# A change to a kernel

A Trainium2 kernel in Tile. Each change is traced through the code before it is run; then its result is given, and at the end why.

## The inputs

From the reference program:

~~~python
D_MODEL = 1024
BATCH = 1
SEQ = 256
DEPTH = 2
GRID_W = 64
CTX_LEN = 256
HEAD_DIM = 64
N_HEADS_A = 8
N_KV_A = 2
N_HEADS_B = 8
N_KV_B = 2
BRANCH_WIDTH = 512
CONV_K = 3
WINDOW = 128
Q_BLOCK = 128
N_BRANCH = 3
N_EXPERTS = 16
EXPERT_HIDDEN = 1024
CAPACITY_FACTOR = 2
ROPE_BASE = 10000.0
EPS = 1e-6
NEG_INF = -1e30
KV_A = N_KV_A * HEAD_DIM
KV_B = N_KV_B * HEAD_DIM
KV_END = 2 * KV_A + 2 * KV_B
OFF_QA = KV_END
OFF_QB = OFF_QA + N_HEADS_A * HEAD_DIM
OFF_CONV = OFF_QB + N_HEADS_B * HEAD_DIM
OFF_GATE = OFF_CONV + 3 * BRANCH_WIDTH
PROJ_WIDTH = OFF_GATE + N_BRANCH * D_MODEL
kernel_name = "hybrid_parallel_gqa_window_shortconv_ecmoe_dit"
_drawn_inputs = setup_inputs
def setup_inputs(seed: int = 0) -> dict:
    key = jax.random.key(seed)
    ks = jax.random.split(key, 22)
    D = D_MODEL
    def nrm(k, shape, scale):
        return jax.random.normal(k, shape, jnp.float32) * scale
    return {
        "x": nrm(ks[0], (BATCH, SEQ, D), 1.0),
        "c": nrm(ks[1], (BATCH, D), 1.0),
        "ctx": nrm(ks[2], (BATCH, CTX_LEN, D), 1.0),
        "c_ctx": nrm(ks[3], (D,), 1.0),
        "w_ada": nrm(ks[4], (DEPTH, D, 6 * D), 0.5 * D ** -0.5),
        "b_ada": nrm(ks[5], (DEPTH, 6 * D), 0.02),
        "g_mix": 1.0 + nrm(ks[6], (DEPTH, D), 0.02),
        "g_ffn": 1.0 + nrm(ks[7], (DEPTH, D), 0.02),
        "w_in": nrm(ks[8], (DEPTH, D, PROJ_WIDTH), D ** -0.5),
        "qg_a": 1.0 + nrm(ks[9], (DEPTH, HEAD_DIM), 0.02),
        "kg_a": 1.0 + nrm(ks[10], (DEPTH, HEAD_DIM), 0.02),
        "qg_b": 1.0 + nrm(ks[11], (DEPTH, HEAD_DIM), 0.02),
        "kg_b": 1.0 + nrm(ks[12], (DEPTH, HEAD_DIM), 0.02),
        "sink_b": nrm(ks[13], (DEPTH, N_HEADS_B), 0.5),
        "conv_w": nrm(ks[14], (DEPTH, CONV_K, BRANCH_WIDTH), CONV_K ** -0.5),
        "w_branch": nrm(ks[15], (DEPTH, N_BRANCH, BRANCH_WIDTH, D), BRANCH_WIDTH ** -0.5),
        "w_out": nrm(ks[16], (DEPTH, D, D), D ** -0.5),
        "w_router": nrm(ks[17], (DEPTH, D, N_EXPERTS), D ** -0.5),
        "w_e_gate": nrm(ks[18], (DEPTH, N_EXPERTS, D, EXPERT_HIDDEN), D ** -0.5),
        "w_e_up": nrm(ks[19], (DEPTH, N_EXPERTS, D, EXPERT_HIDDEN), D ** -0.5),
        "w_e_down": nrm(ks[20], (DEPTH, N_EXPERTS, EXPERT_HIDDEN, D), EXPERT_HIDDEN ** -0.5),
    }
def setup_inputs(seed=0):
    import zlib
    import numpy as np
    out = dict(_drawn_inputs(seed))
    spreads = {}
    factors = {'ctx': 2.706,
     'g_mix': 4.532,
     'g_ffn': 6.314,
     'qg_a': 22.165,
     'kg_a': 23.655,
     'qg_b': 27.698,
     'kg_b': 31.77,
     'sink_b': 8.0}
    for name, (base, spread) in spreads.items():
        noise = np.random.default_rng([zlib.crc32(name.encode()), seed]).standard_normal(out[name].shape)
        drawn = base * np.exp(spread * noise) if base else spread * noise
        out[name] = __import__('jax').numpy.asarray(drawn.astype(out[name].dtype))
    for name, factor in factors.items():
        out[name] = (out[name] * factor).astype(out[name].dtype)
    return out
~~~

## The kernel

This version passes the check below. Parts that the changes do not touch are left out, as marked.

~~~python
from collections import deque
from contextlib import ExitStack
import concourse.bass as bass
import concourse.tile as tile
from concourse import mybir
from concourse._compat import with_exitstack
F32 = mybir.dt.float32
F32R = mybir.dt.float32r
I32 = mybir.dt.int32
AF = mybir.ActivationFunctionType
OP = mybir.AluOpType
AX = mybir.AxisListType
PSUM = bass.MemoryType.PSUM
D = 1024
SEQ = 256
DEPTH = 2
HD = 64
NH = 8
BW = 512
WINDOW = 128
NE = 16
HID = 1024
CAP = 32
EPS = 1e-6
NEG = -1e30
SLOTS = 21
TMP = 4
FILL = [1.5, 0.7]
ADA_AT = {(0, 8 + i): [a] for i, a in enumerate([(0, 6), (0, 7), (0, 8), (0, 9), (0, 4), (0, 5)])}
# ... lines 30 to 32 left out
LIMIT = [(8, 2, 13, 14, 10), (8, 6, 16, 17, 17)]
class Arena:
    def __init__(self, nc, pool, n):
        self.nc, self.pool = nc, pool
        self.free = deque(range(n))
        self.queue = deque()
        self.ready = {}
        self.cap = 0
        self.extra = {}
    def take(self, shape, dtype, name):
        i = self.free.popleft()
        return i, self.extra.get(i, self.pool).tile(shape, dtype, name=f"s{i}", tag=f"slot{i}")
    def give(self, i):
        self.free.append(i)
        self.pump()
    def load(self, key, shape, src, flat=None):
        self.queue.append((key, shape, src, flat))
    def _issue(self):
        key, shape, src, flat = self.queue.popleft()
        i, t = self.take(shape, F32, key)
        if flat:
            self.nc.sync.dma_start(out=t.rearrange(flat), in_=src)
            src = []
        for part, s in (src if isinstance(src, list) else [(slice(0, 128), src)]):
            self.nc.sync.dma_start(out=t[part], in_=s)
        self.ready[key] = (i, t)
    def pump(self):
        while self.queue and self.free and len(self.ready) < self.cap:
            self._issue()
    def limit(self, n):
        self.cap = n
        self.pump()
    def get(self, key):
        while key not in self.ready:
            self._issue()
        return self.ready[key][1]
    def done(self, key):
        self.give(self.ready.pop(key)[0])
@with_exitstack
def hybrid_kernel(ctx, tc, x, c, cx, c_ctx, w_ada, b_ada, g_mix, g_ffn, w_in, qg_a, kg_a, qg_b, kg_b, sink_b,
                  conv_w, w_branch, w_out, w_router, w_e_gate, w_e_up, w_e_down, rope, out):
    nc = tc.nc
    PE, ACT, DVE, POOL = nc.tensor, nc.scalar, nc.vector, nc.gpsimd
    const = ctx.enter_context(tc.tile_pool(name="const", bufs=1))
    big = ctx.enter_context(tc.tile_pool(name="big", bufs=1))
    psum = ctx.enter_context(tc.tile_pool(name="psum", bufs=1, space=PSUM))
    ar = Arena(nc, big, SLOTS)
    def pmm(shape, name="mm"):
        return psum.tile(shape, F32, name=name, tag="mm", bufs=4)
    def ptp(shape, name="tp"):
        return psum.tile(shape, F32, name=name, tag="tp", bufs=1)
    def ppo(shape, name="po"):
        return psum.tile(shape, F32, name=name, tag="po", bufs=1)
    def pss(shape, name="ps"):
        return psum.tile(shape, F32, name=name, tag="ps", bufs=1)
    def bcast(ap, n):
        return bass.AP(tensor=ap.tensor, offset=ap.offset, ap=[[0, 128], [1, n]])
    xs = {}
    def load_x(nm, src):
        ar.load(nm, [128, 2, D], src.rearrange("(t p) d -> p t d", p=128))
    load_x("x0", x[0])
    early = ExitStack()
    epool = early.enter_context(tc.tile_pool(name="early", bufs=1))
    vst = epool.tile([128, 128], F32, name="vst")
    cst = epool.tile([40, 128], F32, name="cst")
# ... lines 98 to 103 left out
    wst = epool.tile([24, 256], F32, name="wst")
# ... lines 105 to 107 left out
    def khalf(key, w, c0, halves=(0, 1)):
        for i in halves:
            ar.load((key, i), [128, 4, 512],
                    w[512 * i:512 * i + 512, c0:c0 + 512].rearrange("(k p) f -> p k f", p=128))
    def rows(key, w, q, parts):
        w = w[256 * q:256 * q + 256]
        if parts == 1:
            ar.load(key, [128, 2, D], w.rearrange("(p k) f -> p (k f)", k=2), "p k f -> p (k f)")
        else:
            w = w.rearrange("(p k) f -> p k f", k=2)
            ar.load(key, [128, 2, D], [((slice(0, 128), i), w[:, i]) for i in range(2)])
    def load_ada(l, cc):
        khalf(("ada", l, cc), w_ada[l], 512 * cc)
    def load_in(l, cc):
        khalf(("in", l, cc), w_in[l], 512 * cc)
    ada_at = dict(ADA_AT)
    def units(l):
        u = [("in", cc) for cc in (0, 1, 2, 4, 5, 3)]
        for b in (2, 0, 1):
            for h in range(2):
                u += [("in", 6 + 2 * b + h), ("br", b, h)]
        u += [("out", 0), ("out", 1)]
        return u
    def load_mixer(l):
        for i, u in enumerate(units(l)):
            if u[0] == "in" and i == 0:
                if l == 0:
                    for q in range(4):
# ... lines 136 to 165 left out
    def load_experts(l):
        def up(e, q):
            for nm, w in (("g", w_e_gate), ("u", w_e_up)):
                rows((nm, l, e, q), w[l, e], q, 2 if e == NE - 1 else 1)
        up(0, 0)
        for e in range(NE):
            parts = 2 if e == NE - 1 else 1
            for q in range(1, 4):
                up(e, q)
            if e + 1 < NE:
                up(e + 1, 0)
            if (l, e) != (DEPTH - 1, NE - 1):
                for q in range(4):
                    rows(("d", l, e, q), w_e_down[l, e], q, parts)
# ... lines 180 to 190 left out
    ip = epool.tile([128, 128], I32, name="ip")
    POOL.iota(ip, pattern=[[1, 128]], base=0, channel_multiplier=-1)
    ident = const.tile([128, 128], F32, name="ident")
    DVE.tensor_scalar(ident, ip, 0.0, None, op0=OP.is_equal)
    mask = const.tile([128, 2, 128], F32, name="mask")
    DVE.tensor_scalar(mask[:, 0], ip, 0.0, NEG, op0=OP.is_gt, op1=OP.mult)
    DVE.tensor_scalar(mask[:, 1], ip, 0.0, NEG, op0=OP.is_lt, op1=OP.mult)
    slots = const.tile([128, CAP], F32, name="slots")
    POOL.iota(slots, pattern=[[1, CAP]], base=1, channel_multiplier=0, allow_small_or_imprecise_dtypes=True)
    sel2 = const.tile([128, 32], F32, name="sel2")
    DVE.tensor_reduce(out=sel2, in_=ident.rearrange("p (j c) -> p c j", j=4), axis=AX.X, op=OP.add)
    sels = [sel2[:, s:s + 1].to_broadcast([128, 128]) for s in range(2)]
    magic = const.tile([128, 1], I32, name="magic")
    DVE.memset(magic, 0x5F3759E0)
    sact = const.tile([128, 8, 32], F32, name="sact")
    DVE.memset(sact, 0.0)
    wr = const.tile([128, 8, 32], F32, name="wr")
    DVE.memset(wr, 0.0)
    ropet = const.tile([128, 2, 2, HD], F32, name="ropet")
    gq = const.tile([128, 4, HD], F32, name="gq")
    nsink = const.tile([128, NH], F32, name="nsink")
    mod = const.tile([128, DEPTH, 4, 2, 8], F32, name="mod")
    stat = const.tile([128, 8, 32], F32, name="stat")
    nst = const.tile([128, 4, 4], F32, name="nst")
    junk = const.tile([128, 512], mybir.dt.bfloat16, name="junk")
    bw = const.tile([128, 2, NE], F32, name="bw")
    bwc = const.tile([32, 2], F32, name="bwc")
    vt = const.tile([128, 112], F32, name="vt")
    ct = const.tile([128, 40], F32, name="ct")
# ... lines 220 to 225 left out
    wt = const.tile([128, 24, 2], F32, name="wt")
# ... lines 227 to 230 left out
    th = epool.tile([128, 16], F32, name="th")
    ACT.activation(th, ct[:, 0:16], AF.Tanh, scale=0.5)
    DVE.tensor_scalar(th, th, 0.5, 0.5, op0=OP.mult, op1=OP.add)
    for s in range(2):
        DVE.tensor_tensor(out=sact[:, :, s], in0=ct[:, 8 * s:8 * s + 8], in1=th[:, 8 * s:8 * s + 8], op=OP.mult)
    early.close()
    def rsqrt(o, v, n):
        t = stat[:, 7, 0:n]
        u = stat[:, 6, 0:n].bitcast(I32)
        y = stat[:, 5, 0:n]
        DVE.tensor_scalar(u, v.bitcast(I32), 1, -1, op0=OP.arith_shift_right, op1=OP.bitwise_xor)
        DVE.tensor_tensor(out=y.bitcast(I32), in0=u, in1=magic.to_broadcast([128, n]), op=OP.add)
        for i in range(3):
            DVE.scalar_tensor_tensor(t, y, -0.5, y, op0=OP.mult, op1=OP.mult)
            DVE.tensor_tensor(out=t, in0=t, in1=v, op=OP.mult)
            DVE.scalar_tensor_tensor(o if i == 2 else y, t, 1.5, y, op0=OP.add, op1=OP.mult)
    gtt = {}
    rows_of = {}
    def ada_a(l, cc, alloc=pmm, keep=None):
        ps = alloc([128, 512], "ada")
        for i in range(2):
            w = ar.get((("ada", l, cc), i))
            for j in range(4):
                PE.matmul(ps[32 * j:32 * j + 32], sact[:, 4 * i + j, :], w[:, j, :], start=(i == 0), stop=(i == 1))
        rows = keep or const.tile([128, 512], F32, name="rows", tag="rows", bufs=1)
        ACT.activation(rows, ps, AF.Copy)
        rows_of[l, cc] = rows
        for i in range(2):
            ar.done((("ada", l, cc), i))
    def gt_tile(l, kind):
        if (l, kind) not in gtt:
            n = 2 if l == 0 else 1
            if n == 2:
                gtt[l, kind] = ar.take([128, 2, D], F32, "gt")
            else:
                if "gtx" not in gtt:
                    i, t = ar.take([128, 2, D], F32, "gtx")
                    gtt["gtx"] = [i, t, 0]
                i, t, k = gtt["gtx"]
# ... lines 270 to 275 left out
    def feats(k):
        return slice(256 * (k // 2) + k % 2, 256 * (k // 2) + 256, 2)
# ... lines 278 to 307 left out
    def ada_q(q, rows, ps):
# ... lines 309 to 316 left out
        for kind, o, r in parts:
            ACT.activation(r, o, AF.Copy)
            o = o[:, 0:4].rearrange("p (b s) -> p b s", b=2)
            for b in range(2):
# ... lines 321 to 327 left out
    def square(src, t, h):
        ACT.activation(junk, src(t)[:, 512 * h:512 * h + 512], AF.Square, scale=D ** -0.5,
                       accum_out=nst[:, h, t:t + 1])
    def inverse(a, b):
        DVE.scalar_tensor_tensor(nst[:, 2, a:b], nst[:, 0, a:b], EPS, nst[:, 1, a:b], op0=OP.add, op1=OP.add)
        rsqrt(nst[:, 3, a:b], nst[:, 2, a:b], b - a)
    def norm(src, dst, tiles):
        inverse(tiles[0], tiles[-1] + 1)
        for h in range(2):
            hs_ = slice(512 * h, 512 * h + 512)
            for t in tiles:
                if t % 2:
                    ACT.activation(dst(t)[:, hs_], src(t)[:, hs_], AF.Copy, scale=nst[:, 3, t:t + 1])
                else:
                    DVE.tensor_scalar(dst(t)[:, hs_], src(t)[:, hs_], nst[:, 3, t:t + 1], None, op0=OP.mult)
    def modulated(y, tiles, l, k, kd, o, alloc):
        ps = alloc([128, 512], "yT")
        for t in tiles:
            PE.transpose(ps[:, 128 * t:128 * t + 128], y(t)[:, 128 * k:128 * k + 128], ident)
        if 0 in tiles:
            ACT.activation(o[:, 0:256], ps[:, 0:256], AF.Identity, scale=mod[:, l, kd + 1, 0, k:k + 1],
                           bias=mod[:, l, kd, 0, k:k + 1])
        if 2 in tiles:
            DVE.tensor_scalar(o[:, 256:512], ps[:, 256:512], mod[:, l, kd + 1, 1, k:k + 1],
                              mod[:, l, kd, 1, k:k + 1], op0=OP.mult, op1=OP.add)
    filler = deque()
    cur = [0, 0]
    def fill(n=None):
        cur[1] += n or FILL[cur[0]]
        while cur[1] >= 1:
            cur[1] -= 1
            while filler:
                try:
                    next(filler[0])
                    break
                except StopIteration:
                    filler.popleft()
    def drain():
        while filler:
            fill(1)
    def mm3(ps, l, r, start, stop):
        (lh, ll), (rh, rl) = l, r
        PE.matmul(ps, lh, rh, start=start, stop=False)
        PE.matmul(ps, lh, rl, start=False, stop=False)
        PE.matmul(ps, ll, rh, start=False, stop=stop)
    def mixer(l, last):
        cur[0] = l
        NTOK = 256 if last else 512
        tiles = [0, 1] if last else [0, 1, 2, 3]
        mix = ExitStack()
        pool = mix.enter_context(tc.tile_pool(name=f"mix{l}", bufs=1))
        def tmp(name="tmp"):
            return pool.tile([128, 512], F32, name=name, tag="tmp", bufs=TMP)
        pieces = deque()
        split_q = deque()
        def plan(keys, n=4):
            for key in keys:
                for kk in range(n):
                    pieces.append((key, kk, kk == n - 1))
        def split_one():
            if not pieces:
                return
            key, kk, over = pieces.popleft()
            w = ar.get(key)
            hi = pool.tile([128, 512], F32R, name="wh", tag="wh", bufs=4)
            lo = pool.tile([128, 512], F32R, name="wl", tag="wl", bufs=4)
            ACT.activation(hi, w[:, kk, :], AF.Copy)
            DVE.tensor_tensor(out=lo, in0=w[:, kk, :], in1=hi.bitcast(F32), op=OP.subtract)
            split_q.append((hi, lo))
            if over:
                ar.done(key)
        def piece():
            while len(split_q) < 4 and pieces:
                split_one()
            return split_q.popleft()
# ... lines 403 to 409 left out
        def take_pair(name, n):
            if n == 512:
                a, b = ar.take([128, 4, n], F32R, name + "h"), ar.take([128, 4, n], F32R, name + "l")
                return [a[0], b[0]], a[1], b[1]
            i, t = ar.take([128, 2, 4, n], F32R, name)
            return [i], t[:, 0], t[:, 1]
        def split_to(hi, lo, src):
            ACT.activation(hi, src, AF.Copy)
            DVE.tensor_tensor(out=lo, in0=src, in1=hi.bitcast(F32), op=OP.subtract)
        identr = pool.tile([128, 128], F32R, name="identr")
        DVE.tensor_copy(identr, ident)
        gcs = pool.tile([128, 2, 2, 4, HD], F32, name="gcs")
# ... lines 422 to 424 left out
        else:
            xt, cxt = xs["x"][1], xs["c"][1]
            iy, yt = ar.take([128, 2, D], F32, "yx")
        src = lambda t: (xt if t < 2 else cxt)[:, t % 2, :]
        dst = lambda t: (yt if t < 2 else cxt)[:, t % 2, :]
        def first_norm(tl):
            for t in tl:
                for h in range(2):
                    square(src, t, h)
            norm(src, dst, tl)
# ... lines 435 to 439 left out
        for part in range(4):
            hs.append(ar.take([128, 8, 256] if last else [128, 4, 512], F32R, f"h{part}"))
        def hpart(i, k, a, b):
            if last:
                return hs[i + 2 * (a // 256)][1][:, k, a % 256:a % 256 + b - a]
            return hs[i + 2 * (k // 4)][1][:, k % 4, a:b]
        def hpair(k, a, b):
            return hpart(0, k, a, b), hpart(1, k, a, b)
        def h_block(k, alloc=pmm, streams=(0, 1)):
            hf = tmp("hf")
            modulated(dst, [t for t in range(4) if t // 2 in streams], l, k, 0, hf, alloc)
            for st in streams:
                a = 256 * st
                split_to(*hpair(k, a, a + 256), hf[:, a:a + 256])
        kv_ps = {}
        def kv_step(k):
            w = piece()
            for t in range(4):
                mm3(kv_ps[t], hpair(k, 128 * t, 128 * t + 128), w, k == 0, k == 7)
        if l == 0:
            kv_ps.update({t: pmm([128, 512], "pt") for t in range(4)})
            for q in range(4):
# ... lines 462 to 464 left out
                for st in range(2):
                    if q == 0 and st == 1:
                        cxt = ar.get("c0")
                        first_norm([2, 3])
                    for k in range(2 * q, 2 * q + 2):
                        h_block(k, (ptp, ppo)[k % 2], [st])
                        if q < 2 and st == 0:
                            split_one()
            ar.done("x0")
            ar.done("c0")
        else:
# ... lines 476 to 479 left out
            for a in ada_at.get((0, "end"), ()):
                ada_a(*a, pss)
                ada_b(*a)
            ar.give(iy)
            ar.give(xs.pop("c")[0])
            kv_ps.update({t: pmm([128, 512], "pt") for t in range(4)})
        def tok_chunk(tl, evac):
            ps = {t: pmm([128, 512], "pt") for t in tl}
            for k in range(8):
                w = piece()
                for t in tl:
                    mm3(ps[t], hpair(k, 128 * t, 128 * t + 128), w, k == 0, k == 7)
                    fill()
            for t in tl:
                evac(t, ps[t])
        def feat_chunk(nk, rhs, evac):
            ps = [pmm([128, NTOK], "pf") for _ in range(4)]
            for k in range(nk):
                wh, wl = piece()
                for b in range(4):
                    s = slice(128 * b, 128 * b + 128)
                    mm3(ps[b], (wh[:, s], wl[:, s]), rhs(k), k == 0, k == nk - 1)
                    fill()
            for b in range(4):
                evac(b, ps[b])
        unit = [0]
        def ada_step():
            for a in ada_at.get((l, unit[0]), ()):
                ada_a(*a)
                ada_b(*a)
            unit[0] += 1
# ... lines 511 to 516 left out
        for i in range(4):
            q.dma_start(out=wr[:, 2 * i:2 * i + 2, 0:NE],
                        in_=w_router[l, 256 * i:256 * i + 256].rearrange("(p k) e -> p k e", k=2))
        for t in range(2):
# ... lines 521 to 528 left out
        ar.limit(LIMIT[l][1])
        ikT = [ar.take([128, 4, 512], F32R, f"k{i}") for i in range(2)]
        iv = ar.take([128, 2048], F32, "v")
        kT, v = [a[1] for a in ikT], iv[1][:, 0:1024].rearrange("p (t f) -> p t f", t=4)
        P = iv[1][:, 1024:2048].rearrange("p (a k) -> p a k", a=2)
        iraw = [ar.take([128, 4, 512], F32, f"raw{b}") for b in range(2)]
        def evac_kv(t, ps):
            raw = iraw[0][1]
            ACT.activation(raw[:, t, :], ps, AF.Copy)
        def prep_kv():
            raw = iraw[0][1]
            ss = stat[:, 3, 0:16]
            rk = raw.rearrange("p t (b c) -> p t b c", b=2)
            for t in range(4):
# ... lines 543 to 549 left out
            DVE.tensor_scalar(ss, ss, 1.0 / HD, EPS, op0=OP.mult, op1=OP.add)
            r = stat[:, 4, 0:16]
            rsqrt(r, ss, 16)
            yield
            for t in range(4):
# ... lines 555 to 577 left out
                t3 = [pool.tile([128, 512], F32R, name="t3", tag="tmp", bufs=TMP) for _ in range(2)]
                t4 = [a.rearrange("p (g u d) -> p g u d", u=2, d=HD) for a in t3]
                ACT.activation(t4[0], twice, AF.Copy)
                DVE.tensor_tensor(out=t4[1], in0=twice, in1=t4[0].bitcast(F32), op=OP.subtract)
                yield
                for i in range(2):
                    pt = ptp([128, 4, 128], "kTp")
                    for g in range(4):
                        PE.transpose(pt[:, g, :].bitcast(F32R), t3[i][:, 128 * g:128 * g + 128], identr)
                    ACT.activation(kT[i][:, :, 128 * t:128 * t + 128], pt, AF.Copy)
                    yield
        def evac_q(b):
            def f(t, ps):
                ACT.activation(iraw[1 - b][1][:, t, :], ps, AF.Copy)
            return f
        def prep_q(b):
            qT[b] = [ar.take([128, 2048 // NTOK, NTOK], F32R, "qT") for _ in range(8 * NTOK // 2048)]
            raw = iraw[1 - b][1]
            n = 8 * len(tiles)
            ss = stat[:, 3, 0:n]
            for t in tiles:
                sq = tmp("sq")
                ACT.activation(sq, raw[:, t, :], AF.Square)
# ... lines 601 to 603 left out
            DVE.tensor_scalar(ss, ss, 1.0 / HD, EPS, op0=OP.mult, op1=OP.add)
            r = stat[:, 4, 0:n]
            rsqrt(r, ss, n)
            yield
            for t in tiles:
# ... lines 609 to 627 left out
                t3 = [pool.tile([128, 512], F32R, name="t3", tag="tmp", bufs=TMP) for _ in range(2)]
                for i in range(2):
                    t4 = t3[i].rearrange("p (g u d) -> p g u d", u=2, d=HD)
                    ACT.activation(t4[:, :, 0, :], o[:, 4 * i:4 * i + 4], AF.Copy)
                    DVE.tensor_tensor(out=t4[:, :, 1, :], in0=o[:, 4 * i:4 * i + 4], in1=t4[:, :, 0, :].bitcast(F32),
                                      op=OP.subtract)
                yield
                for i in range(2):
# ... lines 636 to 640 left out
                    else:
                        o4 = qT[b][0][1][:, 4 * i:4 * i + 4, 128 * t:128 * t + 128]
                    ACT.activation(o4, pt, AF.Copy)
                    yield
            if b == 0:
# ... lines 646 to 648 left out
        def iraw_free(i):
            ar.give(iraw[i][0])
        opair = {}
        def attention(b):
            opair[b] = take_pair(f"o{b}", NTOK)
            _, oh, ol = opair[b]
            ipt = [ar.take([128, 4, 4, 128], F32, "PT") for _ in range(2)]
            for t in tiles:
                lat = t < 2
                nk = 4 if lat else 2
                k0 = 0 if lat else 2
                kw = 128 * nk
                mx, nb, sm, rc, es = [stat[:, 0, 8 * j:8 * j + 8] for j in range(4)] + [stat[:, 1, 0:8]]
                held = {}
                def scores(i):
                    S = held[0] = pss([128, 2, 512], "S")
                    for a in range(2):
                        for part in range(2):
                            PE.matmul(S[:, a, 0:kw], qhead(b, 2 * i + a)[:, 128 * t:128 * t + 128],
                                      kT[part][:, 2 * b + i // 2, 128 * k0:512], start=(part == 0), stop=(part == 1))
                    if lat and b == 1:
                        c0 = 128 if t == 0 else 0
                        DVE.tensor_tensor(out=S[:, :, c0:c0 + 128], in0=S[:, :, c0:c0 + 128],
# ... lines 672 to 678 left out
                def weights(i):
                    S = held.pop(0)
                    h = slice(2 * i, 2 * i + 2)
                    for a in range(2):
                        j = 2 * i + a
                        ACT.activation(P[:, a, 0:kw], S[:, a, 0:kw], AF.Exp, scale=0.125,
                                       bias=nb[:, j:j + 1], accum_out=sm[:, j:j + 1])
                    if b == 1:
                        DVE.tensor_tensor(out=es[:, h], in0=nb[:, h], in1=nsink[:, h], op=OP.subtract)
                        ACT.activation(es[:, h], es[:, h], AF.Exp)
                def scale(i):
                    h = slice(2 * i, 2 * i + 2)
                    if b == 1:
                        DVE.tensor_tensor(out=sm[:, h], in0=sm[:, h], in1=es[:, h], op=OP.add)
                    DVE.reciprocal(rc[:, h], sm[:, h])
                    for a in range(2):
                        j = 2 * i + a
                        DVE.tensor_scalar(P[:, a, 0:kw], P[:, a, 0:kw], rc[:, j:j + 1], None, op0=OP.mult)
                def transp(i, a):
                    pt = ptp([128, 4, 128], "PTp")
                    for kt in range(nk):
                        PE.transpose(pt[:, kt, :], P[:, a, 128 * kt:128 * kt + 128], ident)
                    dstp = ipt[i // 2][1][:, 0:nk, 2 * (i % 2) + a, :]
                    if a == 0:
                        DVE.tensor_copy(dstp, pt[:, 0:nk])
                    else:
                        ACT.activation(dstp, pt[:, 0:nk], AF.Copy)
                for i in range(5):
                    if i < 4:
# ... lines 708 to 714 left out
                    if i < 4:
                        weights(i)
                        yield
                        scale(i)
                        yield
                yield
                O = ppo([128, 512], "O")
# ... lines 722 to 729 left out
                O4 = O.rearrange("p (g q) -> p g q", g=4)
                ACT.activation(oh[:, :, s], O4, AF.Copy)
                DVE.tensor_tensor(out=ol[:, :, s], in0=O4, in1=oh[:, :, s].bitcast(F32), op=OP.subtract)
                yield
# ... lines 734 to 737 left out
        def free_kv():
            for a in ikT:
                ar.give(a[0])
            ar.give(iv[0])
            return
            yield
# ... lines 744 to 751 left out
        ada_step()
        tok_chunk(tiles, evac_q(0))
        filler.append(prep_q(0))
        ada_step()
        while len(filler) > 1:
            fill(1)
        tok_chunk(tiles, evac_q(1))
        filler.append(prep_q(1))
        filler.append(attention(0))
        filler.append(attention(1))
        filler.append(free_kv())
        ada_step()
        ns = 1 if last else 2
        opair[2] = take_pair("o2", NTOK)
        iu, u = ar.take([128, 4, NTOK], F32, "u")
        iw, cv = ar.take([128, 4, NTOK], F32, "cv")
        def st(ap):
            return ap.rearrange("p (s n) -> p s n", s=ns)
        def evac_c(b, ps):
            ACT.activation(u[:, b, :], ps, AF.Copy)
        def evac_x(b, ps):
            DVE.tensor_tensor(out=u[:, b, :], in0=u[:, b, :], in1=ps, op=OP.mult)
        def taps():
            for b in range(4):
                w = [ct[:, 16 + 12 * l + 4 * j + b:17 + 12 * l + 4 * j + b] for j in range(3)]
                DVE.tensor_scalar(cv[:, b, :], u[:, b, :], w[1], None, op0=OP.mult)
                us, cs = st(u[:, b, :]), st(cv[:, b, :])
                DVE.scalar_tensor_tensor(cs[:, :, 1:256], us[:, :, 0:255], w[0], cs[:, :, 1:256],
                                         op0=OP.mult, op1=OP.add)
                DVE.scalar_tensor_tensor(cs[:, :, 0:255], us[:, :, 1:256], w[2], cs[:, :, 0:255],
                                         op0=OP.mult, op1=OP.add)
                yield
        def evac_b(b, ps):
            DVE.tensor_tensor(out=cv[:, b, :], in0=cv[:, b, :], in1=ps, op=OP.mult)
            split_to(opair[2][1][:, b, :], opair[2][2][:, b, :], cv[:, b, :])
# ... lines 787 to 801 left out
        for bi, b in enumerate((2, 0, 1)):
            for h in range(2):
                it, T = ar.take([128, 4, NTOK], F32, "T")
                if len(im) < nm and bi == 0:
                    im.append(ar.take([128, 8 // nm, NTOK], F32, "m"))
                def evac_g(j, ps):
                    ACT.activation(T[:, j, :], ps, AF.Tanh, scale=0.5)
                def evac_p(j, ps):
                    d = 4 * h + j
                    if bi == 0:
                        DVE.scalar_tensor_tensor(mm(d), T[:, j, :], 1.0, ps, op0=OP.add, op1=OP.mult)
                        return
                    DVE.scalar_tensor_tensor(T[:, j, :], T[:, j, :], 1.0, ps, op0=OP.add, op1=OP.mult)
                    DVE.tensor_tensor(out=mm(d), in0=mm(d), in1=T[:, j, :], op=OP.add)
                    if bi == 2:
                        split_to(mg[h][1][:, j, :], mg[h][2][:, j, :], mm(d))
                feat_chunk(8, hrhs, evac_g)
                if bi == 2 and h == 1:
                    for a in hs[:2 if last else 4]:
                        ar.give(a[0])
                ada_step()
                if bi and h == 0:
                    drain()
                if bi == 2 and h == 0:
                    mg = [take_pair(f"mg{i}", NTOK) for i in range(2)]
                feat_chunk(4, lambda k: (opair[b][1][:, k, :], opair[b][2][:, k, :]), evac_p)
# ... lines 828 to 844 left out
        pb = ptp([128, 2, 32], "bwb")
        for s in range(ns):
            PE.matmul(pb[:, s, :], bwc[:, s:s + 1].to_broadcast([32, 128]), ident[0:32, 0:32], start=True, stop=True)
        DVE.tensor_copy(bw[:, 0:ns], pb[:, 0:ns, 0:NE])
        lg = ppo([64, 256], "lg")
        for h in range(2):
            ps = {t: pmm([128, 512], "po") for t in tiles}
            for k4 in range(2):
                ws = [piece() for _ in range(4)]
                for t, k in [(t, k) for k in range(4) for t in tiles] if k4 == 0 else \
                        [(t, k) for t in tiles for k in range(4)]:
                    s = slice(128 * t, 128 * t + 128)
                    mm3(ps[t], (mg[k4][1][:, k, s], mg[k4][2][:, k, s]), ws[k], k4 + k == 0, k4 + k == 4)
                if h == 1:
                    for i in mg[k4][0]:
                        ar.give(i)
            for t in tiles:
                tt = tmp("res")
                DVE.tensor_tensor(out=tt, in0=ps[t], in1=g1[:, t // 2, 512 * h:512 * h + 512], op=OP.mult)
                o = xt(t)[:, 512 * h:512 * h + 512]
                DVE.tensor_tensor(out=o, in0=o, in1=tt, op=OP.add)
                square(xt, t, h)
            if h == 1:
                inverse(0, len(tiles))
            for k in range(4 * h, 4 * h + 4):
                ps = pmm([128, 512], "xT")
                for t in tiles:
                    PE.transpose(ps[:, 128 * t:128 * t + 128], xt(t)[:, feats(k)], ident)
                hT = tmp("hT")
                ACT.activation(hT[:, 0:256], ps[:, 0:256], AF.Copy, scale=mod[:, l, 3, 0, k:k + 1])
                if not last:
                    DVE.tensor_scalar(hT[:, 256:512], ps[:, 256:512], mod[:, l, 3, 1, k:k + 1], None, op0=OP.mult)
                for s in range(ns):
                    PE.matmul(lg[32 * s:32 * s + 32], wr[:, k, :], hT[:, 256 * s:256 * s + 256], start=(k == 0),
                              stop=(k == 7))
            ada_step()
        if l == 0:
            ar.give(gtt.pop((0, 2))[0])
        mix.close()
        return lg
    def experts(l, last, lg):
        tiles = [0, 1] if last else [0, 1, 2, 3]
        ns = 1 if last else 2
        NR = 32 * ns
        NC = 32 * ns
        ex = ExitStack()
        pool = ex.enter_context(tc.tile_pool(name=f"ex{l}", bufs=1))
        if last:
            ar.extra[SLOTS] = ex.enter_context(tc.tile_pool(name="extra", bufs=1))
            ar.give(SLOTS)
        X = lambda t: xs["x" if t < 2 else "c"][1][:, t % 2, :]
        iy = []
        Y = lambda t: iy[t // 2][1][:, t % 2, :]
        rt = pool.tile([64, 4, 256], F32, name="rt", tag="ys0", bufs=1)
        L, Lr, sel, cs = [rt[:, i] for i in range(4)]
        PA = pool.tile([64, 2, 256], F32, name="PA", tag="PA" if last else "SP", bufs=1)
        tk = pool.tile([128, 160], F32, name="tk", tag="XS" if last else "tk", bufs=1)
        m8 = tk[0:64, 128:160]
        DVE.tensor_copy(L[0:NR], lg[0:NR])
        gt_tile(l, 5)
        def gap(first):
            for a in ada_at.get((l, "gap"), ()):
                if a[1] < 10:
                    if not first:
                        ada_a(*a)
                        ada_b(*a)
                elif (a[1] == 10) == first:
                    ada_a(*a, pmm if first else pss, pool.tile([128, 512], F32, name="rows", tag="gu", bufs=2))
        pt = pss([128, 2, 64], "lgT")
        for t in range(2):
            PE.transpose(pt[:, t, 0:NR], L[0:NR, 128 * t:128 * t + 128], ident[0:NR, 0:NR])
        af = tk[:, 0:128].rearrange("p (t r) -> p t r", t=2)
        DVE.memset(af, 0.0)
        av = af[:, :, 0:NR].rearrange("p t (s e) -> p t s e", e=32)[:, :, :, 0:NE]
        lv = pt[:, :, 0:NR].rearrange("p t (s e) -> p t s e", e=32)[:, :, :, 0:NE]
        mx = stat[:, 0, 0:2 * ns].rearrange("p (t s) -> p t s", t=2)
        sm = stat[:, 1, 0:2 * ns].rearrange("p (t s) -> p t s", t=2)
        full = [128, 2, ns, NE]
        rstd = nst[:, 3, 0:2 * ns].rearrange("p (s t) -> p t s", t=2)
        DVE.tensor_tensor(out=av, in0=lv, in1=rstd.unsqueeze(3).to_broadcast(full), op=OP.mult)
        DVE.tensor_tensor(out=av, in0=av, in1=bw[:, 0:ns].unsqueeze(1).to_broadcast(full), op=OP.add)
        DVE.tensor_reduce(out=mx, in_=av, axis=AX.X, op=OP.max)
        DVE.tensor_tensor(out=av, in0=av, in1=mx.unsqueeze(3).to_broadcast(full), op=OP.subtract)
        ACT.activation(av, av, AF.Exp)
        DVE.tensor_reduce(out=sm, in_=av, axis=AX.X, op=OP.add)
        DVE.reciprocal(sm, sm)
        DVE.tensor_tensor(out=av, in0=av, in1=sm.unsqueeze(3).to_broadcast(full), op=OP.mult)
        aff = pool.tile([128, 2 * ns, NE], F32, name="aff")
        DVE.tensor_copy(aff.rearrange("p (s t) e -> p t s e", t=2), av)
        gap(True)
        pt = pss([64, 256], "affT")
        for t in range(2):
            PE.transpose(pt[0:NR, 128 * t:128 * t + 128], af[:, t, 0:NR], ident)
        DVE.tensor_copy(PA[0:NR, 1], pt[0:NR])
        gap(False)
        cur = PA[:, 1]
        for r in range(4):
            DVE.max(out=m8[0:NR, 8 * r:8 * r + 8], in_=cur[0:NR])
            DVE.match_replace(out=Lr[0:NR], in_to_replace=m8[0:NR, 8 * r:8 * r + 8], in_values=cur[0:NR],
                              imm_value=-1.0)
            cur = Lr
        DVE.tensor_tensor(out=sel[0:NR], in0=PA[0:NR, 1], in1=Lr[0:NR], op=OP.not_equal)
        DVE.tensor_tensor_scan(out=cs[0:NR], data0=sel[0:NR], data1=sel[0:NR], initial=0.0, op0=OP.add, op1=OP.max)
        DVE.tensor_tensor(out=PA[0:NR, 0], in0=cs[0:NR], in1=sel[0:NR], op=OP.mult)
        pos = pool.tile([128, 4, NE], F32, name="pos")
        pt = ptp([128, 2, 64], "posT")
        for t in range(2):
            PE.transpose(pt[:, t, 0:NR], PA[0:NR, 0, 128 * t:128 * t + 128], ident[0:NR, 0:NR])
        for s in range(ns):
            DVE.tensor_copy(pos[:, 2 * s:2 * s + 2, :], pt[:, :, 32 * s:32 * s + NE])
        XG, hot = {}, {}
        def one_hot(g):
            if last:
                i, XS = None, gtt[l, 2][1][:, 0].rearrange("p (d e c) -> p d e c", d=8, e=4) if g % 2 else \
                    pool.tile([128, 8, 4, NC], F32, name="XS", tag="XS", bufs=1)
            else:
                i, XS = ar.take([128, 8, 4, NC], F32, "XS")
            XG[g] = (i, XS)
            OH = pool.tile([128, 2 * ns, 4, CAP], F32, name="OH", tag="OH", bufs=1)
            OG = None if last else pool.tile([128, 4, 7, CAP], F32, name="OG", tag="OG", bufs=1)
            hot[g] = (OH, OG)
            for t in tiles:
                DVE.tensor_tensor(out=OH[:, t], in0=pos[:, t, 4 * g:4 * g + 4].unsqueeze(2).to_broadcast([128, 4, CAP]),
                                  in1=slots.unsqueeze(1).to_broadcast([128, 4, CAP]), op=OP.is_equal)
            for b0, n in () if last else ((0, 4), (4, 3)):
                DVE.tensor_tensor(out=OG[:, :, b0:b0 + n], in0=OH[:, :, 0:n],
                                  in1=aff[:, :, 4 * g:4 * g + n].unsqueeze(3).to_broadcast([128, 2 * ns, n, CAP]),
                                  op=OP.mult)
            if g == 0:
                for t in tiles:
                    ACT.activation(OH[:, t], OH[:, t], AF.Copy, scale=nst[:, 3, t:t + 1])
        def gather(g, h):
            OH, XS = hot[g][0], XG[g][1]
            for s in range(ns):
                pt = (ptp, ppo)[(h + s) % 2]([128, 4, 128], "xg")
                for j in range(4):
                    for t in range(2):
                        PE.matmul(pt[:, j, :], (Y if g else X)(2 * s + t)[:, feats(4 * h + j)],
                                  OH[:, 2 * s + t].rearrange("p e c -> p (e c)"), start=(t == 0), stop=(t == 1))
                for j in range(4):
                    d = 4 * h + j
                    o, i_ = XS[:, d, :, 32 * s:32 * s + 32], pt[:, j, :].rearrange("p (e c) -> p e c", e=4)
                    a, b = mod[:, l, 3, s, d:d + 1], mod[:, l, 2, s, d:d + 1]
                    if j % 2:
                        DVE.tensor_scalar(o, i_, a, b, op0=OP.mult, op1=OP.add)
                    else:
                        ACT.activation(o, i_, AF.Identity, scale=a, bias=b)
        back = {}
        def block(e, s, h):
            return (e + s + 2 * h) % 4
        def way_back(e):
            if last:
                pt = ptp([128, 2, 128], "OGT")
                four = pool.tile([128, 2, 4, CAP], F32, name="four", tag="four", bufs=1)
                for t in range(2):
                    DVE.scalar_tensor_tensor(four[:, t], slots.unsqueeze(1).to_broadcast([128, 4, CAP]),
                                             pos[:, t, e:e + 1],
                                             aff[:, t, e:e + 1].unsqueeze(2).to_broadcast([128, 4, CAP]),
                                             op0=OP.is_equal, op1=OP.mult)
                    PE.transpose(pt[:, t, :], four[:, t].rearrange("p e c -> p (e c)"), ident)
                back[e] = pool.tile([128, 2, 128], F32, name="SP", tag="SP", bufs=2)
                ACT.activation(back[e], pt, AF.Copy)
                return
            OG = hot[e // 4][1]
            back[e // 4] = pool.tile([128, 2, 4, 128], F32, name="SP", tag="SP", bufs=1)
            for h in range(2):
                pt = (ptp, ppo)[h]([128, 4, 128], "OGT")
                for t in tiles:
                    o = block(0, 4 - t // 2, -h) % 4
                    PE.transpose(pt[:, t, :], OG[:, t, o:o + 4].rearrange("p e c -> p (e c)"), ident)
                ACT.activation(back[e // 4][:, h], pt, AF.Copy)
        nf = 1 if last else 2
        gps = {}
        def gate_up(e, q, ks=(0, 1)):
            if q == 0 and 0 in ks:
                for f0 in range(nf):
                    gps[f0] = pmm([128, 512], "gu")
            keys = [(nm, l, e, q) for nm in ("g", "u")]
            w = [ar.get(key) for key in keys]
            for k in (2 * q + i for i in ks):
                for fh in range(2):
                    for a in range(2):
                        r0 = NC * (a + 2 * (fh // nf))
                        PE.matmul(gps[fh % nf][r0:r0 + NC], XG[e // 4][1][:, k, e % 4, :],
                                  w[a][:, k % 2, 512 * fh:512 * fh + 512], start=(k == 0), stop=(k == 7))
            if 1 in ks:
                for key in keys:
                    ar.done(key)
        one_hot(0)
        gather(0, 0)
        gate_up(0, 0)
        gate_up(0, 1)
        gather(0, 1)
        for a in ada_at.get((l, "gap"), ()):
            if a[1] >= 10:
                ada_b(*a, pss)
        g2 = [gtt[l, 5][1][:, s, :] for s in range(ns)]
        ar.limit(LIMIT[l][3])
        ys, halves = None, False
        def evac(e, py, h):
            hs_ = slice(512 * h, 512 * h + 512)
            if last:
                DVE.tensor_tensor(out=ys[0][:, hs_], in0=py[:, h, :], in1=g2[0][:, hs_], op=OP.mult)
                return
            for s in range(ns):
                r = slice(32 * block(e, s, h), 32 * block(e, s, h) + 32)
                DVE.tensor_tensor(out=ys[s][r, hs_], in0=py[r, e % 2, :], in1=g2[s][r, hs_], op=OP.mult)
        def scatter(e, h):
            hs_ = slice(512 * h, 512 * h + 512)
            for t in range(2):
                for s in range(ns):
                    po = (ptp, ppo)[(s if ns == 2 else t)]([128, 512], "sc")
                    w = back[e][:, t] if last else back[e // 4][:, h, 2 * s + t]
                    PE.matmul(po, w, ys[s][:, hs_], start=True, stop=True)
                    o = X(2 * s + t)[:, hs_]
                    DVE.tensor_tensor(out=o, in0=o, in1=po, op=OP.add)
                    if e == NE - 1:
                        if last:
                            nc.sync.dma_start(out=out[0, 128 * t:128 * t + 128, hs_], in_=o)
                        else:
                            square(X, 2 * s + t, h)
        def down(e, py, h, qs):
            for q in qs:
                w = ar.get(("d", l, e, h, q // 2) if halves else ("d", l, e, q))
                for ff in range(2 * q, 2 * q + 2):
                    rhs = w[:, ff % 4, :] if halves else w[:, ff % 2, 512 * h:512 * h + 512]
                    r0 = 32 * (ff % 4)
                    PE.matmul(py[r0:r0 + 32, h, :], aT[:, ff, :], rhs, start=(ff < 4), stop=(ff >= 4))
        order = tc.manual_schedule(engines={mybir.EngineType.PE})
        order.__enter__()
        for e in range(NE):
            if e == NE - 2:
                ar.limit(LIMIT[l][4])
            aT = pool.tile([128, 8, NC], F32, name="aT", tag="aT", bufs=2)
            gus = []
            for q in range(2 if e == 0 else 1, 4):
                gate_up(e, q)
                if last and e and q == (1 if e == NE - 1 else 2):
                    way_back(e - 1)
                    scatter(e - 1, 0)
                    scatter(e - 1, 1)
            for f0 in range(nf):
                gu = pool.tile([128, 512], F32, name="gu", tag="gu", bufs=2)
                ACT.activation(gu, gps[f0], AF.Copy)
                gus.append(gu)
            if e == 0:
                iy += [ar.take([128, 2, D], F32, f"y{i}") for i in range(ns)]
                for h in range(2):
                    for t in tiles:
                        ACT.activation(Y(t)[:, 512 * h:512 * h + 512], X(t)[:, 512 * h:512 * h + 512], AF.Copy,
                                       scale=nst[:, 3, t:t + 1])
            if e and not last and e % 4 == 0:
                scatter(e - 1, 0)
                scatter(e - 1, 1)
            if e == NE - 1 if last else e % 4 == 1:
                way_back(e)
            if last or e % 4 == 0:
                ys = [pool.tile([128, D], F32, name="ys", tag=f"ys{s}", bufs=1) for s in range(ns)]
            ahead = e % 4 == 2 and e + 2 < NE
            if ahead:
                one_hot(e // 4 + 1)
                gather(e // 4 + 1, 0)
            if e % 4 == 3:
                i = XG.pop(e // 4)[0]
                if i is not None:
                    ar.give(i)
            if e + 1 < NE:
                gate_up(e + 1, 0, (0,))
            for f0, gu in enumerate(gus):
                pt = pmm([128, 4, 128], "guT")
                for j in range(4):
                    PE.transpose(pt[:, j, :], gu[:, feats(j)], ident)
                pt = pt.rearrange("p j (f a c) -> p f j a c", a=2, c=NC)
                o = aT.rearrange("p (f j) c -> p f j c", j=4)[:, f0:2:nf]
                ACT.activation(o, pt[:, :, :, 0, :], AF.Silu)
                DVE.tensor_tensor(out=o, in0=o, in1=pt[:, :, :, 1, :], op=OP.mult)
            if ahead:
                gather(e // 4 + 1, 1)
            if e + 1 < NE:
                gate_up(e + 1, 0, (1,))
            if last or e % 2 == 0:
                py = pss([128, 2, 512], "py")
            halves = (l, e) == (DEPTH - 1, NE - 1)
            if halves:
                for h in range(2):
                    for i in range(2):
                        down(e, py, h, (2 * i, 2 * i + 1))
                        ar.done(("d", l, e, h, i))
                    evac(e, py, h)
                    scatter(e, h)
                continue
            if last:
                for q in (0, 2):
                    for h in range(2):
                        down(e, py, h, (q, q + 1))
                    for i in (q, q + 1):
                        ar.done(("d", l, e, i))
            else:
                for q in range(4):
                    w = ar.get(("d", l, e, q))
                    for ff in range(2 * q, 2 * q + 2):
                        for h in range(2):
                            for s in range(ns):
                                r0 = 32 * block(e, s, h)
                                PE.matmul(py[r0:r0 + 32, e % 2, :], aT[:, ff, 32 * s:32 * s + 32],
                                          w[:, ff % 2, 512 * h:512 * h + 512], start=(ff == 0), stop=(ff == 7))
                    ar.done(("d", l, e, q))
            for h in range(2):
                evac(e, py, h)
                if e == NE - 1:
                    scatter(e, h)
        order.__exit__(None, None, None)
        for a in iy:
            ar.give(a[0])
        if l == 0:
            ar.give(gtt.pop((0, 5))[0])
        ex.close()
    for l in range(DEPTH):
        last = l == DEPTH - 1
        ar.limit(LIMIT[l][0])
        lg = mixer(l, last)
        experts(l, last, lg)
_INS = ['x', 'c', 'ctx', 'c_ctx', 'w_ada', 'b_ada', 'g_mix', 'g_ffn', 'w_in', 'qg_a', 'kg_a', 'qg_b', 'kg_b',
        'sink_b', 'conv_w', 'w_branch', 'w_out', 'w_router', 'w_e_gate', 'w_e_up', 'w_e_down']
def _rope():
    import numpy as np
    row = np.repeat(np.arange(SEQ // 64, dtype=np.float32), 64)
    col = np.tile(np.arange(64, dtype=np.float32), SEQ // 64)
    inv = (np.float32(10000.0) ** (-np.arange(16, dtype=np.float32) / np.float32(16))).astype(np.float32)
    ang = np.concatenate([row[:, None] * inv, col[:, None] * inv], axis=-1).astype(np.float32)
    co, si = np.cos(ang), np.sin(ang)
    return np.stack([np.concatenate([co, co], -1), np.concatenate([-si, si], -1)], 1).astype(np.float32)
def kernel(**inputs):
    import numpy as _np
    import concourse.bacc as _bacc
    import concourse.tile as _tile
    from concourse import mybir as _mybir
    from concourse.bass_utils import run_bass_kernel_spmd as _run
    nc = _bacc.Bacc("TRN2", target_bir_lowering=False, num_devices=1)
    arrays, args = {}, []
    for name in _INS:
        a = _np.ascontiguousarray(inputs[name])
        arrays[f"in_{name}_dram"] = a
    arrays["in_rope_dram"] = _rope()
    for name, a in arrays.items():
        args.append(nc.dram_tensor(name, a.shape, _mybir.dt.from_np(a.dtype), kind="ExternalInput").ap())
    args.append(nc.dram_tensor("out_0_dram", (1, SEQ, D), _mybir.dt.float32, kind="ExternalOutput").ap())
    with _tile.TileContext(nc) as tc:
        hybrid_kernel(tc, *args)
    r = _run(nc, [arrays], core_ids=[0])
    return r.results[0]["out_0_dram"]
~~~

## The check

Each version is built for the chip and then run in the instruction-level simulator with its race detector on. The run must end, and the outputs must be finite and agree with the reference within bounds. A version can fail by a data race, a semaphore race, a deadlock, NaN or inf, wrong values, a read of memory that it has not written, or a refusal by the build. The simulator fills memory that was never written with NaN and refuses most reads of bytes that still belong to an earlier tile. Tile gives a tile its slot at its first write; tiles of one tag take their slots in the order in which the code first writes them, while other ready work may be reordered; a deadlock over slots is found when the kernel is built.

## Change 1, to the kernel above

~~~diff
--- before.py
+++ after.py
@@ -928,6 +928,7 @@
         ACT.activation(av, av, AF.Exp)
         DVE.tensor_reduce(out=sm, in_=av, axis=AX.X, op=OP.add)
         DVE.reciprocal(sm, sm)
+        ACT.activation(junk[:, 0:1], stat[:, 1, 0:1], AF.Silu)
         DVE.tensor_tensor(out=av, in0=av, in1=sm.unsqueeze(3).to_broadcast(full), op=OP.mult)
         aff = pool.tile([128, 2 * ns, NE], F32, name="aff")
         DVE.tensor_copy(aff.rearrange("p (s t) e -> p t s e", t=2), av)
@@ -1087,12 +1088,6 @@
                 gu = pool.tile([128, 512], F32, name="gu", tag="gu", bufs=2)
                 ACT.activation(gu, gps[f0], AF.Copy)
                 gus.append(gu)
-            if e == 0:
-                iy += [ar.take([128, 2, D], F32, f"y{i}") for i in range(ns)]
-                for h in range(2):
-                    for t in tiles:
-                        ACT.activation(Y(t)[:, 512 * h:512 * h + 512], X(t)[:, 512 * h:512 * h + 512], AF.Copy,
-                                       scale=nst[:, 3, t:t + 1])
             if e and not last and e % 4 == 0:
                 scatter(e - 1, 0)
                 scatter(e - 1, 1)
@@ -1118,6 +1113,14 @@
                 o = aT.rearrange("p (f j) c -> p f j c", j=4)[:, f0:2:nf]
                 ACT.activation(o, pt[:, :, :, 0, :], AF.Silu)
                 DVE.tensor_tensor(out=o, in0=o, in1=pt[:, :, :, 1, :], op=OP.mult)
+            if e == NE - 1 and not last:
+                ACT.activation(junk[:, 0:1], aT[:, 7, 0:1], AF.Exp)
+            if e == 0:
+                iy += [ar.take([128, 2, D], F32, f"y{i}") for i in range(ns)]
+                for h in range(2):
+                    for t in tiles:
+                        ACT.activation(Y(t)[:, 512 * h:512 * h + 512], X(t)[:, 512 * h:512 * h + 512], AF.Copy,
+                                       scale=nst[:, 3, t:t + 1])
             if ahead:
                 gather(e // 4 + 1, 1)
             if e + 1 < NE:
~~~

### Trace

1. The diff, in order.
 - Hunk 1 adds an ACT Silu from `stat[:, 1, 0:1]` into `junk[:, 0:1]` (bf16), after `DVE.reciprocal(sm, sm)`.
 - Hunk 2 removes the `e == 0` block that takes the `iy` slots and fills Y from X.
 - Hunk 3 adds, for layer 0 and `e == 15`, an ACT Exp from `aT[:, 7, 0:1]` into `junk[:, 0:1]`. It also puts the Y block back after the Silu loop. No pool or tag is new.

2. Hunk 1: who writes the operand? `sm` is `stat[:, 1, 0:2 * ns]`, so column 0 exists for ns 2 and ns 1. The reduce and then the reciprocal write it on 128 partitions. The sum of exponentials of max-subtracted logits lies in [1, 16], so the reciprocal lies in [1/16, 1] and Silu is finite. Both operands are [128, 1] SBUF, and the DVE-to-ACT dependency is on a tracked tile. The next DVE line only reads `sm`. `junk` is otherwise the discarded output of `square`, also on ACT. This closes.

3. Hunks 2 and 3: does the slot order change? At `e == 0` the lines between the old and new places are the `ys` tiles, `gate_up(1, 0, (0,))`, the guT transposes and Silu. `way_back` needs e % 4 == 1 (layer 0) or e == 15 (last), `ahead` needs e % 4 == 2, and XG.pop needs e % 4 == 3; all are skipped. `gate_up` with ks `(0,)` calls no `done`, so no `give` or `pump` runs. Its `get` asks for `("g", l, 1, 0)` and `("u", l, 1, 0)`, queued right after expert 0's eight gate/up pieces. The caps of 14 and 17 let them be issued as those eight are released, so `get` issues nothing and `take` pops the same slots.

4. Is there room? Layer 0: 14 ready + x + c + gt(0,5) + XS + two y = 20 of 21, and the next XS makes 21. Last layer: 17 + x + gtx + one y = 20 of 22. Enough.

5. Can Y be filled too late? X is first changed by `scatter(e - 1, ...)`: in the last layer at e = 1, q = 2; in layer 0 at e = 4. Both follow the new place. Y is first read by `gather(1, 0)` at e = 2. For e = 0, `gather(0, ...)` reads X. The factor `nst[:, 3]` is rewritten only by a later `inverse`. This closes.

6. Does the move make a cycle with the manual PE order? The Y copies are ACT work. Their slots' former readers are earlier matmuls, and the Silus ahead wait on guT transposes that wait on `gu` copies already issued. No later PE instruction is needed.

7. Exp at e = 15, layer 0: is its input written? nf = 2, so f0 = 1 covers aT blocks 4 to 7, all columns. Block 7, column 0 is written by Silu and then the DVE multiply. The shape is [128, 1], and the instruction is legal.

8. Is its value bounded? The added line has no scale, bias or max subtraction. Its input is silu(gate) * up for one token over 128 hidden features. `g_ffn` is about 6.3 after the factor. The ada scale has deviation about 0.3 (`w_ada` deviation 0.5 / 32, 1024 terms, silu(c) rms about 0.6). If the partly hidden `mod` lines carry g * (1 + scale), the input has rms near 6.6. Expert weights of deviation 1/32 give gate and up deviations near 6.6, so the product scale is about 43.5.

9. fp32 Exp overflows above about 88.7, which is 2.04 of that scale. For two independent normals the chance that both are positive with a product above 2.04 is about 0.015. Over 128 features about 1.9 overflow, so at least one does with a chance near 85 percent. bf16 has the same range and also holds inf. The Trainium skill's ScalarE page says exp tables send special inputs to constants, and it promises no clamp to a finite value here.

10. Does the inf spread? `junk` is never read as an input, and later Squares overwrite it. The output stays right. Only a finiteness test on intermediate writes would catch it.

11. Weighing: the moved block and the Silu close. The riskiest new access is the Exp of `aT[:, 7, 0:1]`, ordered and written but unbounded. The likeliest failure is inf on the way; the version passes if only outputs are tested or the drawn column stays below 88.7. The forecast leans narrowly to the inf.

Verdict before the run: it produces NaN or inf (chance of passing: 47 in 100).

### Result

The version produced NaN or inf.

~~~text
NonfiniteError: dt.float32@aT_6765_set+448:[[512, 128], [1, 1]]_acted has 6 nonfinite elements, 4.6875%
~~~

## Trying a fix

Steps 8 and 9 found this fault: offset 448 is 7 * 64, the Exp's `aT[:, 7, 0:1]`, and 6 of 128 results (4.6875%) are nonfinite. The repair tried here is to bound the exponent while keeping the operand that orders the Exp; a small `scale` does both.

~~~diff
--- before.py
+++ after.py
@@ -1115,5 +1115,5 @@
                 DVE.tensor_tensor(out=o, in0=o, in1=pt[:, :, :, 1, :], op=OP.mult)
             if e == NE - 1 and not last:
-                ACT.activation(junk[:, 0:1], aT[:, 7, 0:1], AF.Exp)
+                ACT.activation(junk[:, 0:1], aT[:, 7, 0:1], AF.Exp, scale=1e-6)
             if e == 0:
                 iy += [ar.take([128, 2, D], F32, f"y{i}") for i in range(ns)]
~~~

The scale is applied before the function, so products near 43.5 and their tails of a few hundred become exponents far below 0.001, and Exp returns about 1. The read still follows the Silu and multiply. No tile, slot or order changes. The added Silu reads [1/16, 1] and needs no such bound. What remains is a fault in the last layer, which the stopped run may not have reached. Chance of passing: 93 in 100.

The patched version passed the check.

The run confirms that the scaled `Exp` ends the nonfinite result and that the outputs stay within bounds; the patched version was not run on a chip. The patch cures the fault and gives up no part of the change: instruction and dependency remain. Its bound holds for `aT` below about 8.87e7, not for every finite value. The moved Y block and the added Silu passed only together with it.

## Why change 1 failed

The deciding rule comes from the message: a nonfinite activated value fails the check even where the result is discarded. Before the change the lines were protected because `aT` was written there by Silu and a multiply and fed to no `Exp`; the printed router `Exp` runs after `mx` is subtracted.

On a chip the output would not be harmed. In the printed code `junk` is only a discarded destination, and this call has no accumulator output, so only the checker objects. No chip run exists; whether its table yields inf here is not run.

The trace in hindsight. Steps 8 and 9 decided it. The run shows 6 overflows where the estimate was about 1.9, so that estimate was low but on the right side. Steps 8 and 9 rested on left-out `mod` lines and an assumed distribution. Step 9 also reads the ScalarE page too narrowly: that page of the Trainium skill lists a clamp of out-of-range inputs to ±max before the lookup, so the overflow rests on the simulator's message and not on the page.

The result settles the doubt left in step 11: the test covers this intermediate value and not only the outputs. Step 10's point that the inf stays in `junk` stands on the printed code. The patched version keeps the added Silu and the moved Y block, so its passing run found no fault in what steps 2 to 6 argued.

To carry over. When a dummy activation is added to a kernel, check that its result stays finite for every operand value that the test's input factors can give, even if its output is discarded. For an `Exp` on live data, check that the scale or a subtracted maximum keeps the argument below about 88.7.
